# A change to a kernel

A Trainium2 kernel in Tile for eight cores. Each change is traced through the code before it is run; then its result is given, and at the end why.

## The inputs

From the reference program:

~~~python
D_MODEL = 2048
BATCH = 1
SEQ = 256
DEPTH = 2
N_MIXERS = 2
N_HEADS = 16
HEAD_DIM = D_MODEL // N_HEADS
DSA_KV_HEADS = 4
DSA_GROUP = N_HEADS // DSA_KV_HEADS
IDX_HEADS = 16
IDX_DIM = 128
TOPK_MAX = 256
Q_BLOCK = 128
D_FF = 5632
CONV_WIDTH = 3
ROPE_THETA = 10000.0
NORM_EPS = 1e-6
N_A_LAYERS = (DEPTH + 1) // 2
N_B_LAYERS = DEPTH // 2
DSA_Q_COLS = N_HEADS * HEAD_DIM
DSA_KV_COLS = DSA_KV_HEADS * HEAD_DIM
DSA_QI_COLS = IDX_HEADS * IDX_DIM
DSA_KI_COLS = IDX_DIM
DSA_WI_COLS = IDX_HEADS
DSA_IN_COLS = DSA_Q_COLS + 2 * DSA_KV_COLS + DSA_QI_COLS + DSA_KI_COLS + DSA_WI_COLS
kernel_name = "hybrid_stickbreaking_dsa_convffn"
_drawn_inputs = setup_float32
def setup_float32(seed: int = 0) -> dict:
    key = jax.random.key(0)
    ks = jax.random.split(key, 16)
    f32 = jnp.float32
    def nrm(k, shape, fan_in):
        return jax.random.normal(k, shape, f32) * (fan_in ** -0.5)
    def gain(k, shape):
        return 1.0 + 0.02 * jax.random.normal(k, shape, f32)
    return {
        "x": jax.random.normal(ks[0], (BATCH, SEQ, D_MODEL), f32),
        "attn_norm_g": gain(ks[1], (DEPTH, D_MODEL)),
        "ffn_norm_g": gain(ks[2], (DEPTH, D_MODEL)),
        "sb_w_qkv": nrm(ks[3], (N_A_LAYERS, D_MODEL, 3 * N_HEADS * HEAD_DIM), D_MODEL),
        "sb_w_o": nrm(ks[4], (N_A_LAYERS, N_HEADS * HEAD_DIM, D_MODEL), N_HEADS * HEAD_DIM),
        "dsa_w_in": nrm(ks[5], (N_B_LAYERS, D_MODEL, DSA_IN_COLS), D_MODEL),
        "dsa_q_norm_g": gain(ks[6], (N_B_LAYERS, HEAD_DIM)),
        "dsa_k_norm_g": gain(ks[7], (N_B_LAYERS, HEAD_DIM)),
        "dsa_ik_norm_g": gain(ks[8], (N_B_LAYERS, IDX_DIM)),
        "dsa_w_o": nrm(ks[9], (N_B_LAYERS, N_HEADS * HEAD_DIM, D_MODEL), N_HEADS * HEAD_DIM),
        "ffn_w_up": nrm(ks[10], (DEPTH, D_MODEL, 2 * D_FF), D_MODEL),
        "ffn_conv_w": nrm(ks[11], (DEPTH, CONV_WIDTH, 2 * D_FF), CONV_WIDTH),
        "ffn_conv_b": 0.01 * jax.random.normal(ks[12], (DEPTH, 2 * D_FF), f32),
        "ffn_w_down": nrm(ks[13], (DEPTH, D_FF, D_MODEL), D_FF),
    }
def setup_float32(seed=0):
    import zlib
    import numpy as np
    out = dict(_drawn_inputs(seed))
    spreads = {}
    factors = {'dsa_q_norm_g': 8.0, 'dsa_k_norm_g': 8.0, 'dsa_ik_norm_g': 3.512, 'ffn_conv_b': 3.808}
    for name, (base, spread) in spreads.items():
        noise = np.random.default_rng([zlib.crc32(name.encode()), seed]).standard_normal(out[name].shape)
        drawn = base * np.exp(spread * noise) if base else spread * noise
        out[name] = __import__('jax').numpy.asarray(drawn.astype(out[name].dtype))
    for name, factor in factors.items():
        out[name] = (out[name] * factor).astype(out[name].dtype)
    return out
def setup_inputs():
    return {k: jnp.asarray(v).astype(jnp.bfloat16) for k, v in setup_float32(0).items()}
~~~

## The kernel

This version passes the check below. Parts that the changes do not touch are left out, as marked.

~~~python
import math
import numpy as np
import concourse.bass as bass
from concourse import mybir
F32 = mybir.dt.float32
BF = mybir.dt.bfloat16
FP = mybir.dt.float16
ALU = mybir.AluOpType
ACT = mybir.ActivationFunctionType
AX = mybir.AxisListType
G = [list(range(8))]
AGB = 4
K1 = 5
EPS = 1e-6
NEG = -1.0e30
SC = 1.0 / math.sqrt(128.0)
def input_shard_spec():
    eight = ("core_a", "core_b", "hbm")
    return {
        "sb_w_o": (None, None, eight),
        "dsa_w_o": (None, None, eight),
        "ffn_w_down": (None, None, eight),
    }
def _consts():
# ... lines 25 to 33 left out
    c, s = np.cos(ang), np.sin(ang)
    cos = np.concatenate([c, c], 0)
    sin = np.concatenate([-s, s], 0)
    return np.concatenate([ident, ones, low, strict, nstrict, causal, cos, sin], 1).astype(np.float32)
def kernel(tc, ins, outs):
    nc = tc.nc
    out = outs[0]
    pid = nc.sync.partition_id()
    cst_d = nc.inline_tensor(_consts(), name="cst_tab")
    own_d = nc.inline_tensor(np.eye(8, dtype=np.float32), name="own_tab")
    idb_d = nc.inline_tensor(np.eye(128, dtype=np.float32).astype(mybir.dt.np(BF)), name="idb_tab")
    from contextlib import ExitStack
    es = ExitStack()
    with es:
        wp = es.enter_context(tc.sbuf_pool(name="wp", bufs=1))
        cp = es.enter_context(tc.sbuf_pool(name="cp", bufs=1))
        ap_ = es.enter_context(tc.sbuf_pool(name="ap", bufs=1))
        pp = es.enter_context(tc.psum_pool(name="pp", bufs=1))
        es.enter_context(tc.manual_schedule())
        def bank(name):
            return pp.tile([128, 512], F32, name=name, tag="mm", bufs=5)
        def small(name, dt=F32):
            return pp.tile([128, 2048 // mybir.dt.size(dt)], dt, name=name, tag="sm", bufs=3)
        nc.scalar.preload_act_table_set("natural_log_exp_and_others")
        x_d = ins["x"][0]
        xt = [ap_.tile([128, 2048], BF, name=f"xt{t}", tag="four", bufs=2) for t in range(2)]
        gst = cp.tile([25, 128], BF, name="gst")
        cst = cp.tile([128, 8 * 128 + 256], F32, name="cst")
        idb = cp.tile([128, 128], BF, name="idb")
        wqkv_d = ins["sb_w_qkv"][0]
        wbig = wp.tile([128, 16, 768], BF, name="wqkv", tag="win", bufs=1)
        def lqkv(j, eng):
            eng.dma_start(
                out=wbig[:, :, j * 256 : (j + 1) * 256],
                in_=wqkv_d[:, bass.ds(pid * 256 + j * 2048, 256)].rearrange("(k p) c -> p k c", p=128),
            )
        nc.scalar.dma_start(out=gst[0:16, :], in_=ins["attn_norm_g"][0].rearrange("(r p) -> r p", p=128))
        nc.scalar.dma_start(out=idb[:], in_=idb_d[:, :])
        nc.scalar.dma_start(out=cst[:, 0:256], in_=cst_d[:, 0:256])
        nc.sync.dma_start(out=xt[0][:], in_=x_d[0:128, :])
        lqkv(0, nc.sync)
        nc.sync.dma_start(out=xt[1][:], in_=x_d[128:256, :])
        lqkv(1, nc.sync)
        nc.sync.dma_start(out=cst[:, 256:1280], in_=cst_d[:, 256:1280])
        lqkv(2, nc.sync)
        xo_t = ap_.tile([128, 2, 256], BF, name="xo_t", tag="k1", bufs=K1)
        nc.sync.dma_start(out=xo_t[:], in_=x_d[:, bass.ds(pid * 256, 256)].rearrange("(b p) f -> p b f", p=128))
        def load_wo(name, eng):
            w = wp.tile([128, 16, 256], BF, name=name, tag="wo", bufs=1)
            eng.dma_start(out=w[:], in_=ins[name][0].rearrange("(k p) c -> p k c", p=128))
            return w
        wo0 = load_wo("sb_w_o", nc.sync)
        for n, r0 in (("attn_norm_g", 16), ("ffn_norm_g", 18)):
            l = 1 if n == "attn_norm_g" else 0
            nc.sync.dma_start(out=gst[r0 : r0 + 2, :], in_=ins[n][l, bass.ds(pid * 256, 256)].rearrange("(r p) -> r p", p=128))
        nc.sync.dma_start(out=gst[20:22, :], in_=ins["ffn_norm_g"][1, bass.ds(pid * 256, 256)].rearrange("(r p) -> r p", p=128))
        for r, n in ((22, "dsa_q_norm_g"), (23, "dsa_k_norm_g"), (24, "dsa_ik_norm_g")):
            nc.sync.dma_start(out=gst[r : r + 1, :], in_=ins[n][0:1, :])
        cstg = ap_.tile([11, 8, 128], BF, name="cstg", tag="t2", bufs=4)
        cw, cb = ins["ffn_conv_w"], ins["ffn_conv_b"]
        for half in range(2):
            off = pid * 704 + half * 5632
            nc.sync.dma_start(
                out=cstg[half * 5 : half * 5 + 5, 0:6, :],
                in_=cw[:, :, bass.ds(off, 640)].rearrange("l j (i p) -> i (l j) p", p=128),
            )
            nc.sync.dma_start(
                out=cstg[half * 5 : half * 5 + 5, 6:8, :],
                in_=cb[:, bass.ds(off, 640)].rearrange("l (i p) -> i l p", p=128),
            )
            nc.sync.dma_start(
                out=cstg[10:11, 0:6, half * 64 : half * 64 + 64],
                in_=cw[:, :, bass.ds(off + 640, 64)].rearrange("l j (i p) -> i (l j) p", p=64),
            )
            nc.sync.dma_start(
                out=cstg[10:11, 6:8, half * 64 : half * 64 + 64],
                in_=cb[:, bass.ds(off + 640, 64)].rearrange("l (i p) -> i l p", p=64),
            )
        pida = nc.scalar.partition_id()
        def load_up(l):
            w = wp.tile([128, 16, 1408], BF, name=f"up{l}", tag="up", bufs=1)
# ... lines 115 to 120 left out
            def chunk(c, half):
                if half == 0:
                    part(c * 352, 0, c * 352, 352)
                elif c == 0:
                    part(768, 1, 0, 352)
                else:
                    part(1120, 1, 352, 288)
                    part(704, 1, 640, 64)
            return w, [lambda c=c, h=h: chunk(c, h) for c in range(2) for h in range(2)]
        def load_down(l):
            d = ins["ffn_w_down"][l].rearrange("(r q) c -> r q c", q=704)
            w = wp.tile([128, 8, 5, 256], BF, name=f"dn{l}", tag="dn", bufs=1)
            m = wp.tile([128, 8, 256], BF, name=f"dnm{l}", tag="dnm", bufs=1)
            def chunk(c):
                if c < 4:
                    for r in (2 * c, 2 * c + 1):
                        nc.scalar.dma_start(out=w[:, r], in_=d[r, 0:640, :].rearrange("(i p) c -> p i c", p=128))
                else:
                    for u in range(2):
                        nc.scalar.dma_start(out=m[u * 64 : u * 64 + 64], in_=d[:, 640:704, :].rearrange("r p c -> p r c"))
            return (w, m), [lambda c=c: chunk(c) for c in range(5)]
        ident = cst[:, 0:128]
        ones = cst[:, 128:256]
# ... lines 144 to 149 left out
        epst = cp.tile([128, 1], F32, name="epst")
        nc.gpsimd.memset(epst[:], EPS)
        mine = cp.tile([128, 8], F32, name="mine")
        nc.sync.dma_start(out=mine[:], in_=own_d[bass.ds(pid, 1), :].to_broadcast([128, 8]))
        lneps = cp.tile([128, 1], F32, name="lneps")
        nc.gpsimd.memset(lneps[:], math.log(EPS))
        idh = cp.tile([128, 128], FP, name="idh")
        nc.vector.tensor_copy(idh[:], ident)
        gp = cp.tile([128, 25], F32, name="gp")
        tps = small("gtp", BF)
        nc.tensor.transpose(tps[:, 0:16], gst[0:16, :], idb[0:16, 0:16])
        nc.vector.tensor_copy(gp[:, 0:16], tps[:, 0:16])
        def at(shape, dt, name, tag, bufs):
            return ap_.tile(shape, dt, name=name, tag=tag, bufs=bufs)
        def exchange(dst, src, prep, tb, ns=4200):
            with tc.collective(replica_groups=G, shared_outs=[dst], sems=1, stream=tb) as cc:
                (recv,) = cc.sems
                prep()
                inc = cc.remote_dma_broadcast_einops(dst, src, remote_sem=recv, repeat="R p f -> S p R f")
                cc.wait_inc(recv, inc, acquire=[dst], expected_ns=ns)
        def mms(ps, pairs, start=True, stop=True):
            n = len(pairs)
            for i, (l, r) in enumerate(pairs):
                nc.tensor.matmul(ps, l, r, start=start and i == 0, stop=stop and i == n - 1)
        def split(dst_hi, dst_lo, src):
            nc.scalar.copy(dst_hi, src)
            nc.vector.tensor_tensor(dst_lo, src, dst_hi, ALU.subtract)
        def bcast_rstd(rs, name):
            dg = at([128, 128], F32, f"dg_{name}", "dg", 2)
            nc.vector.tensor_scalar(dg[:], ident, rs, None, ALU.mult)
            ps = small(f"bcp_{name}")
            nc.tensor.matmul(ps[:, 0:128], ones, dg[:], start=True, stop=True)
            bc = at([128, 128], F32, f"bc_{name}", "bc", 3)
            nc.vector.tensor_copy(bc[:], ps[:, 0:128])
            return bc
        def rstd_col(ss, name):
            rs = at([128, 1], F32, f"rs_{name}", "rs", 4)
            nc.scalar.activation(rs[:], ss, ACT.Ln, bias=epst[:], scale=1.0 / 2048.0)
            nc.scalar.activation(rs[:], rs[:], ACT.Exp, scale=-0.5)
            return rs
        def go(g, n=1):
            for _ in range(n):
                next(g)
        def fin(g):
            for _ in g:
                pass
# ... lines 196 to 199 left out
        def enter_t(tb, q):
            ps = small(f"xtp{tb}{q}", BF)
            xps[tb, q] = ps
            for i in range(4):
                k = q * 4 + i
                nc.tensor.transpose(ps[:, i * 128 : (i + 1) * 128], xt[tb][:, k * 128 : (k + 1) * 128], idb[:])
        def enter_e(tb, q):
# ... lines 207 to 212 left out
            for i in range(4):
# ... lines 214 to 216 left out
                )
        def enter_s(tb):
            ss = at([128, 1], F32, f"ss0_{tb}", "ss", 2)
            junk = at([128, 2048], BF, f"junk{tb}", "ag", AGB)
            nc.scalar.activation(junk[:], xt[tb][:], ACT.Square, accum_out=ss[:])
            rc0[tb] = rstd_col(ss[:], f"l0{tb}")
        def enter_bc(tb):
            bc0[tb] = bcast_rstd(rc0[tb][:], f"l0{tb}")
        gsw = cp.tile([128, 3], F32, name="gsw")
        tabc = cp.tile([128, 2, 2, 2, 128], FP, name="tabc")
        tabi = cp.tile([128, 2, 2, 128], F32, name="tabi")
        cvp = cp.tile([128, 8, 12], F32, name="cvp")
# ... lines 229 to 262 left out
        def qk0(tb, w):
            h = h0[tb]
            ps = bank(f"qk{w}ps{tb}")
            for j in range(2):
                c0 = w * 256 + j * 128
                mms(ps[:, j * 128 : (j + 1) * 128], [(wbig[:, k, c0 : c0 + 128], h[:, pr, k, :]) for pr, k in rhs0])
            if bc0[tb] is None:
                enter_bc(tb)
            q32 = at([128, 2, 128], F32, f"q32_{tb}{w}", "k1", K1)
            ps3 = ps[:, 0:256].rearrange("p (a b) -> p a b", a=2)
            nc.vector.scalar_tensor_tensor(q32[:], ps3, SC if w == 0 else 1.0, bc3(bc0[tb][:], 2), ALU.mult, ALU.mult)
            t = at([128, 2, 2, 128], FP, f"qk{tb}{w}", "qk", 4)
            split(t[:, 0], t[:, 1], q32[:])
            qk[tb][w] = t
# ... lines 277 to 284 left out
        O = [None, None]
        def attn0(tb):
            nst = tb + 1
            W = nst * 128
            def t2(name):
                return at([128, 2, 256], F32, f"{name}{tb}", "t2", 4)
            zp = bank(f"z{tb}")
            z = zp[:, 0 : 2 * W].rearrange("p (h s) -> p h s", h=2)
            for hh in range(2):
                for st in range(nst):
                    mms(
                        z[:, hh, st * 128 : st * 128 + 128],
                        [(qk[st][1][:, a, hh, :], qk[tb][0][:, b, hh, :]) for a, b in P3],
                    )
            az = t2("az")
            e = az
            dsl = slice(tb * 128, tb * 128 + 128)
            nc.scalar.activation(az[:, :, 0:W], z, ACT.Abs)
            nc.scalar.activation(e[:, :, 0:W], az[:, :, 0:W], ACT.Exp, scale=-1.0)
            nc.scalar.activation(e[:, :, 0:W], e[:, :, 0:W], ACT.Ln, bias=1.0)
            sp = t2("sp")
            nc.vector.scalar_tensor_tensor(sp[:, :, 0:W], z, 0.0, e[:, :, 0:W], ALU.max, ALU.add)
            nc.vector.tensor_tensor(sp[:, :, dsl], sp[:, :, dsl], bc3(strict, 2), ALU.mult)
            la = t2("la")
            nc.scalar.copy(la[:, :, 0:W], z)
            nc.vector.tensor_tensor(la[:, :, dsl], la[:, :, dsl], bc3(nstrict, 2), ALU.add)
            yield
            ctp = bank(f"ct{tb}")
            ct = ctp[:, 0 : 2 * W].rearrange("p (h s) -> p h s", h=2)
            for st in range(nst):
                prs = [(low, sp[:, :, st * 128 : st * 128 + 128])]
                if st < tb:
                    prs.append((ones, sp[:, :, dsl]))
                mms(ct[:, :, st * 128 : st * 128 + 128], prs)
            a = at([128, 2, 2, 256], FP, f"a{tb}", "t2", 4)
            for hh in range(2):
                nc.vector.tensor_tensor(la[:, hh, 0:W], la[:, hh, 0:W], ct[:, hh, :], ALU.subtract)
                nc.scalar.activation(la[:, hh, 0:W], la[:, hh, 0:W], ACT.Exp)
                nc.scalar.copy(a[:, 0, hh, 0:W], la[:, hh, 0:W])
            for hh in range(2):
                nc.vector.tensor_tensor(a[:, 1, hh, 0:W], la[:, hh, 0:W], a[:, 0, hh, 0:W], ALU.subtract)
            yield
            op = bank(f"o{tb}")
            for hh in range(2):
                mms(
                    op[:, hh * 128 : hh * 128 + 128],
                    [
                        (vv[st][:, x_, hh * 128 : hh * 128 + 128], a[:, y_, hh, st * 128 : st * 128 + 128])
                        for st in range(nst)
                        for x_, y_ in P3
                    ],
                )
            pay = at([128, 512], FP, f"opay{tb}", "k1", K1)
            ev = at([128, 8, 512], FP, f"oev{tb}", "ag", AGB)
            exchange(ev[:], pay[:], lambda: split(pay[:, 0:256], pay[:, 256:512], op[:, 0:256]), tb)
            O[tb] = lambda k, pr: ev[:, k // 2, pr * 256 + (k % 2) * 128 : pr * 256 + (k % 2) * 128 + 128]
            yield
        def wo(tb, w, npr, name):
            ps = [bank(f"wo_{name}{f}") for f in range(2)]
            for f in range(2):
                mms(
                    ps[f][:, 0:128],
                    [(w[:, k, f * 128 : f * 128 + 128], O[tb](k, pr)) for k in range(16) for pr in range(npr)],
                )
            return [p[:, 0:128] for p in ps]
        def send_x(parts, gcol, tb, name, pair, mid=None):
            xn = xown[tb]
            nf = 512 if pair else 256
            pay = at([128, nf // 2 + 1], F32, f"xpay_{name}", "xpay", 2)
            p16 = pay[:].bitcast(FP)
            ev = at([128, 8, nf // 2 + 1], F32, f"xev_{name}", "ag" if pair else "four", AGB if pair else 2)
            sq = at([128, 2, 128], F32, f"sq_{name}", "k1", K1)
            def prep():
                for f in range(2):
                    nc.vector.tensor_tensor(xn[:, f, :], parts[f], xown[tb][:, f, :], ALU.add)
                    nc.scalar.activation(sq[:, f, :], xn[:, f, :], ACT.Square)
                for f in range(2):
                    hi = p16[:, f * 128 : f * 128 + 128]
                    g = gp[:, gcol + f : gcol + f + 1]
                    nc.scalar.activation(hi, xn[:, f, :], ACT.Copy, scale=g)
                    if pair:
                        nc.vector.scalar_tensor_tensor(p16[:, 256 + f * 128 : 384 + f * 128], xn[:, f, :], g, hi, ALU.mult, ALU.subtract)
                if mid is not None:
                    mid()
                ps = small(f"ssp_{name}")
                mms(ps[:, 0:1], [(sq[:, f, :], ones[:, 0:1]) for f in range(2)])
                nc.vector.tensor_copy(pay[:, nf // 2 : nf // 2 + 1], ps[:, 0:1])
            exchange(ev[:], pay[:], prep, tb)
            e16 = ev[:].rearrange("p r f -> p (r f)").bitcast(FP)
            st_ = nf + 2
            def acc(k, pr):
                o = (k // 2) * st_ + pr * 256 + (k % 2) * 128
                return e16[:, o : o + 128]
            R = {"acc": acc}
            def recv():
                ss = at([128, 1], F32, f"ss_{name}", "ss", 2)
                nc.vector.tensor_reduce(ss[:], ev[:, :, nf // 2], AX.X, ALU.add)
                R["rs"] = rstd_col(ss[:], name)
            def recv_bc():
                R["bc"] = bcast_rstd(R["rs"][:], name)
            R["recv"], R["recv_bc"] = recv, recv_bc
            return R
        halos = [cp.tile([128, 11, 2], F32, name="halo0")]
        halo1 = cp.tile([128, 11, 2], FP, name="halo1")
        HB = {0: 0, 1: 1, 5: 2, 6: 3, 2: 4, 3: 5, 7: 6, 8: 7, 10: 8, 4: 9, 9: 10}
        ncb = cp.tile([128, 11], F32, name="ncb")
        PIECES = [((0, 1), (5, 2), (3, 4)), ((0, 1), (2, 3), (5, 4))]
        def ffn_up(l, tb, R, ws, npr, res):
# ... lines 393 to 402 left out
            def slot(i):
                if i == 5 or i == 2:
                    return 1, int(i == 2)
                return (0 if i < 2 else 2), (i in (1, 4)) * npr
# ... lines 407 to 411 left out
            def at_unit(q, fn):
                later.setdefault(q, []).append(fn)
            def stage1(q, last):
# ... lines 415 to 427 left out
                else:
                    nc.scalar.activation(c[:], ut[:, 2:130], ACT.Identity, bias=bias, scale=w(2))
                cv[j] = c
                at_unit(q + 1, lambda: stage2(q, j, ut, c, w))
            def stage2(q, j, ut, c, w):
                nc.vector.scalar_tensor_tensor(c[:], ut[:, 1:129], w(1), c[:], ALU.mult, ALU.add)
                nc.vector.scalar_tensor_tensor(c[:], ut[:, 0:128], w(0), c[:], ALU.mult, ALU.add)
                if j < 5:
                    gate(j, c[:], 128)
                elif j < 10:
                    glu(q, j - 5, cv[j][:], 128)
                else:
                    gate(5, c[0:64, :], 64)
                    vs = at([64, 128], F32, f"vs{l}{tb}", "lo", 1)
                    nc.scalar.copy(vs[:], c[64:128, :])
                    at_unit(q + 2, lambda: glu(q + 1, 5, vs[:], 64))
            def gate(i, g, np_):
                s = at([128, 128], F32, f"s{l}{tb}{i}", "sl", 3)
                se = s[0:np_, :]
                nc.scalar.activation(se, g, ACT.Exp, scale=-1.0)
                nc.scalar.activation(se, se, ACT.Ln, bias=1.0)
                nc.scalar.activation(se, se, ACT.Exp, scale=-1.0)
                sg[i] = (s, g)
            def glu(q, i, v, np_):
                s, g = sg.pop(i)
                se = s[0:np_, :]
                p, s0 = piece(i)
                nc.vector.tensor_tensor(se, se, g, ALU.mult)
                if npr == 1 and np_ == 128:
                    nc.vector.tensor_tensor(p[:, s0, :], se, v, ALU.mult)
                else:
                    nc.vector.tensor_tensor(se, se, v, ALU.mult)
                    nc.scalar.copy(p[0:np_, s0, :], se)
                    at_unit(q + 2, lambda: low_part(i, s, p, s0, np_))
                if i in (1, 2):
                    at_unit(q + 2, lambda: gather(i - 1, lambda: None))
            def low_part(i, s, p, s0, np_):
                if np_ == 128:
                    nc.vector.tensor_tensor(p[:, s0 + 1, :], s[:], p[:, s0, :], ALU.subtract)
                else:
                    nc.vector.tensor_tensor(s[0:64, :], s[0:64, :], p[0:64, s0, :], ALU.subtract)
                    nc.scalar.copy(p[64:128, s0, :], s[0:64, :])
            def gather(pi, prep):
                n = 2 * npr if pi != 1 else npr + 1
                t = piece(PIECES[l][pi][0])[0]
                ev = at([128, 8, n, 128], FP, f"pv{l}{tb}{pi}", "ag", AGB)
                exchange(ev[:].rearrange("p r s t -> p r (s t)"), t[:, 0:n, :].rearrange("p s t -> p (s t)"), prep, tb)
                res.append((ev, n))
            def vec(q):
                if q == 0:
# ... lines 478 to 485 left out
            for q, j in enumerate(order):
                pso = bank(f"up{l}{tb}{q}")[:, 0:128]
                psb[j] = pso
                mms(pso, [(lhs(k, j), acc(k, pr)) for k in range(16) for pr in range(npr)])
                if q < 10:
                    vec(q)
                    yield
            def prep():
                vec(10)
                for q in range(11, 15):
                    for fn in later.pop(q, []):
                        fn()
            gather(2, prep)
            yield
        dgw = cp.tile([128, 11, 3, 128], FP, name="dgw")
        def diag(j):
            for x in range(3):
                nc.scalar.activation(dgw[:, j, x, :], ident, ACT.Copy, scale=cvp[:, 3 + x, j : j + 1])
        class Up1:
# ... lines 505 to 507 left out
            def slot(self, i):
                pi = 0 if i < 2 else (1 if i < 4 else 2)
                if pi not in self.src:
                    self.src[pi] = at([128, 2, 128], FP, f"pd{self.tb}{pi}", "pc", 2)
                return self.src[pi], ({5: 0, 4: 1}[i] if pi == 2 else i % 2)
            def mm(self, G):
                acc, ws = self.R["acc"], self.ws
                ps = bank(f"up1{self.tb}{G[0]}")
                for n, j in enumerate(G):
                    o = 640 if j == 10 else (j // 5) * 768 + (j % 5) * 128
                    mms(ps[:, n * 128 : n * 128 + 128], [(ws[:, k, o : o + 128], acc(k, 0)) for k in range(16)])
                return ps
            def ev(self, G, ps):
                n, tb = len(G), self.tb
                ut = at([128, 4, 130], FP, f"ug{tb}{G[0]}", "ug", 4)
                bc = bc3(self.R["bc"][:], n)
                nc.vector.tensor_tensor(
                    ut[:, 0:n, 2:130], ps[:, 0 : n * 128].rearrange("p (a b) -> p a b", a=n), bc, ALU.mult
                )
                st = HB[G[1]] - HB[G[0]] if n > 1 else 1
                h = halo1[:, HB[G[0]] : HB[G[0]] + (n - 1) * st + 1 : st, :]
                if tb == 0:
                    nc.vector.memset(ut[:, 0:n, 0:2], 0.0)
                    nc.vector.tensor_copy(h, ut[:, 0:n, 128:130])
                else:
                    nc.vector.tensor_copy(ut[:, 0:n, 0:2], h)
                return ut
            def cv(self, G, ut):
                c = small(f"cv1{self.tb}{G[0]}")
                for n, j in enumerate(G):
                    mms(c[:, n * 128 : n * 128 + 128], [(dgw[:, j, x, :], ut[:, n, x : x + 128]) for x in range(3)])
                return c
            def gate(self, G, c, sg):
                ng = sum(1 for j in G if j < 5 or j == 10)
                if ng == 0:
                    return
                s = at([128, 2, 128], F32, f"sg{self.tb}{G[0]}", "t2", 4)
                m = 64 if G[0] == 10 and ng == 1 else 128
                for n in range(ng):
                    j = G[n]
                    mj = 64 if j == 10 else 128
                    nc.scalar.activation(s[0:mj, n, :], c[0:mj, n * 128 : n * 128 + 128], ACT.Exp, bias=ncb[0:mj, j : j + 1], scale=-1.0)
                    if mj == 64 and ng > 1:
                        nc.scalar.copy(s[64:128, n, :], ident[64:128, :])
                nc.scalar.activation(s[0:m, 0:ng, :], s[0:m, 0:ng, :], ACT.Ln, bias=1.0)
                nc.scalar.activation(s[0:m, 0:ng, :], s[0:m, 0:ng, :], ACT.Exp, scale=-1.0)
                for n in range(ng):
                    j = G[n]
                    mj = 64 if j == 10 else 128
                    nc.vector.scalar_tensor_tensor(
                        s[0:mj, n, :], c[0:mj, n * 128 : n * 128 + 128], cvp[0:mj, 7, j : j + 1], s[0:mj, n, :], ALU.add, ALU.mult
                    )
                    sg[5 if j == 10 else j] = s[0:mj, n, :]
                    if j == 10:
                        vs = at([64, 128], F32, f"vs1{self.tb}", "lo", 1)
                        nc.scalar.activation(vs[:], c[64:128, n * 128 : n * 128 + 128], ACT.Identity, bias=cvp[64:128, 7, 10:11])
                        p, s0 = self.slot(5)
                        nc.vector.tensor_tensor(s[0:64, n, :], s[0:64, n, :], vs[:], ALU.mult)
                        nc.scalar.copy(p[0:64, s0, :], s[0:64, n, :])
                        nc.vector.tensor_tensor(s[0:64, n, :], s[0:64, n, :], p[0:64, s0, :], ALU.subtract)
                        nc.scalar.copy(p[64:128, s0, :], s[0:64, n, :])
            def val(self, G, c, sg):
                for n, j in enumerate(G):
                    if 5 <= j < 10:
                        p, s0 = self.slot(j - 5)
                        nc.vector.scalar_tensor_tensor(
                            p[:, s0, :], c[:, n * 128 : n * 128 + 128], cvp[:, 7, j : j + 1], sg.pop(j - 5), ALU.add, ALU.mult
                        )
            def gather(self, pi, prep):
                ev = at([128, 8, 2, 128], FP, f"pv1{self.tb}{pi}", "ag", AGB)
                t = self.src[pi]
                exchange(ev[:].rearrange("p r s t -> p r (s t)"), t[:].rearrange("p s t -> p (s t)"), prep, self.tb, 3000)
                self.res.append((ev, 2))
        def up1_packed(U):
            groups = [[0, 1, 5, 6], [2, 3, 7, 8], [10, 4, 9]]
            ps = []
            for G in groups:
                ps.append(U.mm(G))
                yield
            U.R["recv"]()
            U.R["recv_bc"]()
            for pi, G in enumerate(groups):
                ut = U.ev(G, ps[pi])
                c = U.cv(G, ut)
                U.slot(PIECES[1][pi][0])
                def prep():
                    sg = {}
                    U.gate(G, c, sg)
                    U.val(G, c, sg)
                U.gather(pi, prep)
                yield
        def up1_stream(U):
            groups = [[0, 5], [1, 6], [2, 7], [3, 8], [10], [4], [9]]
            send = {1: 0, 3: 1}
            sg = {}
            prev = None
            def rest(G, ps):
                ut = U.ev(G, ps)
                c = U.cv(G, ut)
                U.gate(G, c, sg)
                U.val(G, c, sg)
            for n, G in enumerate(groups):
                ps = U.mm(G)
                if n == 0:
                    U.R["recv"]()
                    U.R["recv_bc"]()
                if prev is not None:
                    rest(*prev)
                    if n - 1 in send:
                        U.gather(send[n - 1], lambda: None)
                prev = (G, ps)
                if n < len(groups) - 1:
                    yield
            U.gather(2, lambda: rest(*prev))
            yield
        def wslots(l, pi, r, npr):
            w, m = DN[l]
            out_ = []
            sl = 0
            for i in PIECES[l][pi]:
                if i == 5:
                    out_.append((sl, m[:, r, :]))
                    sl += 1
                else:
                    for pr in range(npr):
                        out_.append((sl, w[:, r, i, :]))
                        sl += 1
            return out_
        def down0(tb, res, parts):
            ps = [bank(f"dn{tb}{f}") for f in range(2)]
            for pi in range(3):
                ev, n = res[pi]
                for f in range(2):
                    mms(
                        ps[f][:, 0:128],
                        [
                            (w[:, f * 128 : f * 128 + 128], ev[:, r, s, :])
                            for r in range(8)
                            for s, w in wslots(0, pi, r, 2)
                        ],
                        start=pi == 0,
                        stop=pi == 2,
                    )
                    if pi == 2:
                        parts.append(ps[f][:, 0:128])
                yield
        qi, ki, wic = [None, None], [None, None], [None, None]
        q1, k1, v1 = [[None, None], [None, None]], [None, None], [None, None]
        def swap_rope(ps, tb, slot, name):
# ... lines 657 to 659 left out
            t1 = at([128, 128], F32, f"t1_{name}", "r5", 4)
            if slot is None:
                ct_, st_ = cosT[:, tb * 128 : tb * 128 + 128], sinT[:, tb * 128 : tb * 128 + 128]
            else:
                ct_, st_ = tabi[:, tb, 0, :], tabi[:, tb, 1, :]
            nc.vector.tensor_tensor(t1[:], ps, ct_, ALU.mult)
            nc.vector.tensor_tensor(sw[:], sw[:], st_, ALU.mult)
            nc.vector.tensor_tensor(t1[:], t1[:], sw[:], ALU.add)
            return t1
        def head_sq(ps, name):
            sq = at([128, 128], F32, f"hsq_{name}", "r5", 4)
            nc.scalar.activation(sq[:], ps, ACT.Square)
            return sq
        def head_rms(sq, n, R, r):
            sp_ = small("hss")
            nc.tensor.matmul(sp_[:, 0 : n * 128], ones, sq, start=True, stop=True)
            e2 = R["e2"][:] if n == 1 else bc3(R["e2"][:], n)
            sp3 = sp_[:, 0 : n * 128]
            if n > 1:
# ... lines 679 to 681 left out
            nc.scalar.activation(r, r, ACT.Exp, scale=-0.5)
            return r
        kp2 = [(k, pr) for k in range(16) for pr in range(2)]
        def idx(tb, R, pay_out):
            acc = R["acc"]
            nst = tb + 1
            W = nst * 128
            psw = small(f"wi{tb}")
            mms(psw[:, 0:16], [(acc(k, pr), win[:, k, 384:400]) for k, pr in kp2])
            wc = at([128, 2], F32, f"wic{tb}", "wi", 2)
            wm = at([128, 2, 8], F32, f"wim{tb}", "wim", 2)
            nc.vector.tensor_tensor(wm[:], psw[:, 0:16].rearrange("p (r h) -> p h r", h=2), mine[:].unsqueeze(1).to_broadcast([128, 2, 8]), ALU.mult)
            nc.vector.tensor_reduce(wc[:], wm[:], AX.X, ALU.add)
            ps = bank(f"ip{tb}")
            pk = ps[:, 0:128]
            mms(pk, [(win[:, k, 256:384], acc(k, pr)) for k, pr in kp2])
            R["recv"]()
            R["recv_bc"]()
            e2 = at([128, 128], F32, f"e2_{tb}", "b2", 2)
            nc.scalar.activation(e2[:], R["bc"][:], ACT.Ln)
            nc.scalar.activation(e2[:], e2[:], ACT.Exp, bias=lneps[:], scale=-2.0)
            R["e2"] = e2
            sq = head_sq(pk, f"i{tb}")
            rr = swap_rope(pk, tb, 2, f"i{tb}")
            yield
            t = at([128, 2, 2, 128], FP, f"qi{tb}", "qk", 4)
            kt = at([128, 2, 128], FP, f"ki{tb}", "ki", 2)
            ki[tb] = kt
            r = at([128, 2, 256], F32, f"rl{tb}", "t2", 4)
            for hh in range(2):
                p = bank(f"iq{tb}{hh}")[:, 0:128]
                mms(p, [(win[:, k, hh * 128 : hh * 128 + 128], acc(k, pr)) for k, pr in kp2])
                if hh == 0:
                    hr = head_rms(sq[:], 1, R, at([128, 128], F32, f"hr_i{tb}", "r5", 4)[:])
                    nc.vector.tensor_tensor(rr[:], rr[:], hr, ALU.mult)
                    split(kt[:, 0, :], kt[:, 1, :], rr[:])
                    yield
                rq = swap_rope(p, tb, None, f"q{tb}{hh}")
                split(t[:, 0, hh, :], t[:, 1, hh, :], rq[:])
            yield
            def score(hh):
                lg = bank(f"lg{tb}{hh}")
                for st in range(nst):
                    o = st * 128
                    mms(lg[:, o : o + 128], [(t[:, a, hh, :], ki[st][:, b, :]) for a, b in P3])
                return lg
            pay = at([128, 256], F32, f"scp{tb}", "k1", K1)
            ev = at([128, 8, W], F32, f"sev{tb}", "ag", AGB)
            def prep():
                for hh in range(2):
                    lg = score(hh)
                    nc.scalar.activation(r[:, hh, 0:W], lg[:, 0:W], ACT.Relu)
                nc.vector.tensor_scalar(pay[:, 0:W], r[:, 0, 0:W], wc[:, 0:1], None, ALU.mult)
                nc.vector.scalar_tensor_tensor(pay[:, 0:W], r[:, 1, 0:W], wc[:, 1:2], pay[:, 0:W], ALU.mult, ALU.add)
            exchange(ev[:], pay[:, 0:W], prep, tb)
            pay_out.append(ev)
            yield
        SB = [None, None]
        def topk(tb, ev):
            W = (tb + 1) * 128
            sc = at([128, 256], F32, f"sc{tb}", "k1", K1)
            s_ = sc[:, 0:W]
            nc.vector.tensor_reduce(s_, ev[:].rearrange("p r f -> p f r"), AX.X, ALU.add)
            dsl = slice(tb * 128, tb * 128 + 128)
            nc.vector.tensor_tensor(sc[:, dsl], sc[:, dsl], causal, ALU.add)
            yield
            wk = at([128, 256], F32, f"wk{tb}", "k1", K1)
            m8 = at([128, 8], F32, f"m8_{tb}", "m8", 2)
            cur = sc
            for it in range(8):
                nc.vector.max(m8[:], cur[:, 0:W])
                if it < 7:
                    nc.vector.match_replace(wk[:, 0:W], m8[:], cur[:, 0:W], -3.0e38)
                    cur = wk
                yield
            th = at([128, 1], F32, f"th{tb}", "th", 2)
            nc.vector.tensor_scalar(th[:], m8[:, 7:8], -1.0e29, None, ALU.max)
            sb = at([128, 256], F32, f"sb{tb}", "v0", 2)
            nc.vector.tensor_scalar(sb[:, 0:W], s_, th[:], NEG, ALU.is_lt, ALU.mult)
            SB[tb] = sb
            yield
        def vproj1(tb, R):
            ps = bank(f"v1p{tb}")
            mms(ps[:, 0:128], [(R["acc"](k, 0), win[:, k, 400:528]) for k in range(16)])
            v = at([128, 128], FP, f"v1_{tb}", "v1", 2)
            nc.scalar.activation(v[:], ps[:, 0:128], ACT.Copy, scale=R["rs"][:])
            v1[tb] = v
        def qkproj1(tb, R):
            ps = bank(f"qp{tb}")
            for n, c0 in enumerate((528, 656, 784)):
                mms(ps[:, n * 128 : n * 128 + 128], [(win[:, k, c0 : c0 + 128], R["acc"](k, 0)) for k in range(16)])
                yield
            p3 = ps[:, 0:384].rearrange("p (a b) -> p a b", a=3)
            t3 = lambda nm: at([128, 3, 128], F32, f"{nm}_q{tb}", "t2", 4)
            sq, sw, t1 = t3("sq"), t3("sw"), t3("t1")
            nc.scalar.activation(sq[:], p3, ACT.Square)
            nc.scalar.copy(sw[0:64], p3[64:128])
            nc.scalar.copy(sw[64:128], p3[0:64])
            for cs, (dst, src) in enumerate(((t1, p3), (sw, sw[:]))):
                nc.vector.tensor_tensor(dst[:, 0:2, :], src[:, 0:2, :], bc3(tabc[:, tb, 0, cs, :], 2), ALU.mult)
                nc.vector.tensor_tensor(dst[:, 2, :], src[:, 2, :], tabc[:, tb, 1, cs, :], ALU.mult)
            yield
            hr = t3("hr")
            head_rms(sq[:].rearrange("p a b -> p (a b)"), 3, R, hr[:])
            nc.vector.tensor_tensor(t1[:], t1[:], sw[:], ALU.add)
            t = at([128, 3, 128], FP, f"qk1_{tb}", "q1", 2)
            nc.vector.tensor_tensor(t[:], t1[:], hr[:], ALU.mult)
            q1[tb] = [t[:, 0, :], t[:, 1, :]]
            k1[tb] = t[:, 2, :]
            yield
        def attn1(tb):
            nst = tb + 1
            W = nst * 128
            ps = small(f"s1{tb}")
            s3 = ps[:, 0 : 2 * W].rearrange("p (h s) -> p h s", h=2)
            for hh in range(2):
                for st in range(nst):
                    nc.tensor.matmul(s3[:, hh, st * 128 : st * 128 + 128], q1[tb][hh], k1[st], start=True, stop=True)
            yield
            sb = SB[tb]
            sm = at([128, 2, 256], F32, f"sm{tb}", "t2", 4)
            mx = at([128, 6], F32, f"mx{tb}", "mx", 2)
            p = at([128, 2, 256], FP, f"p{tb}", "k1", K1)
            rc = at([128, 2], F32, f"rcp{tb}", "rcp", 2)
            dg = at([128, 2, 128], FP, f"pdg{tb}", "pdg", 1)
            for hh in range(2):
                nc.vector.tensor_tensor(sm[:, hh, 0:W], s3[:, hh, :], sb[:, 0:W], ALU.add)
                nc.vector.tensor_reduce(mx[:, hh : hh + 1], sm[:, hh, 0:W], AX.X, ALU.max)
                nc.vector.tensor_scalar(mx[:, 2 + hh : 3 + hh], mx[:, hh : hh + 1], -SC, None, ALU.mult)
                nc.scalar.activation(
                    p[:, hh, 0:W], sm[:, hh, 0:W], ACT.Exp, bias=mx[:, 2 + hh : 3 + hh], scale=SC, accum_out=mx[:, 4 + hh : 5 + hh]
                )
            for hh in range(2):
                nc.vector.reciprocal(rc[:, hh : hh + 1], mx[:, 4 + hh : 5 + hh])
                nc.vector.tensor_scalar(dg[:, hh, :], idh[:], rc[:, hh : hh + 1], None, ALU.mult)
            yield
            pt = at([128, 2, 256], FP, f"pt{tb}", "k1", K1)
            op = small(f"o1{tb}")
            tp = [small(f"ptp{tb}{hh}") for hh in range(2)]
            pay = at([128, 256], FP, f"op1{tb}", "k1", K1)
            ev = at([128, 8, 256], FP, f"oe1{tb}", "ag", AGB)
            def prep():
                for hh in range(2):
                    for st in range(nst):
                        o = st * 128
                        nc.tensor.matmul(tp[hh][:, o : o + 128], p[:, hh, st * 128 : st * 128 + 128], dg[:, hh, :], start=True, stop=True)
                    (nc.scalar.copy if hh == 0 else nc.vector.tensor_copy)(pt[:, hh, 0:W], tp[hh][:, 0:W])
                for hh in range(2):
                    o = hh * 128
                    mms(op[:, o : o + 128], [(v1[st][:], pt[:, hh, st * 128 : st * 128 + 128]) for st in range(nst)])
                nc.scalar.copy(pay[:], op[:, 0:256])
            exchange(ev[:], pay[:], prep, tb, 3500)
            O[tb] = lambda k, pr: ev[:, k // 2, (k % 2) * 128 : (k % 2) * 128 + 128]
            yield
        def down1(tb, res):
            ps = bank(f"fd{tb}")
            for pi in range(3):
                ev, n = res[pi]
                mms(
                    ps[:, 0:256],
                    [(ev[:, r, s, :], w) for r in range(8) for s, w in wslots(1, pi, r, 1)],
                    start=pi == 0,
                    stop=pi == 2,
                )
                if pi == 0:
                    for f in range(2):
                        nc.tensor.matmul(ps[:, f * 128 : f * 128 + 128], xown[tb][:, f, :], ident, start=False, stop=False)
                yield
            yo = at([128, 256], BF, f"yo{tb}", "yo", 2)
            ya = at([128, 8, 256], BF, f"ya{tb}", "ag", AGB)
            exchange(ya[:], yo[:], lambda: nc.scalar.copy(yo[:], ps[:, 0:256]), tb, 3000)
            nc.sync.dma_start(out=out[0, tb * 128 : (tb + 1) * 128, :].rearrange("p (r f) -> p r f", r=8), in_=ya[:])
            yield
        DN = [None, None]
        for q in range(3):
            enter_t(0, q)
        for q in range(4):
            enter_e(0, q)
            if q == 0:
                enter_t(0, 3)
        enter_s(0)
        qk0(0, 0)
        qk0(0, 1)
        A, B = attn0(0), attn0(1)
        for q in range(3):
            enter_t(1, q)
        go(A)
        for q in range(3):
            enter_e(1, q)
        up0, lu0 = load_up(0)
        DN[0], ld0 = load_down(0)
        lu0[0]()
        v0(0)
        enter_t(1, 3)
        enter_e(1, 3)
        go(A)
        lu0[1]()
        enter_s(1)
        qk0(1, 0)
        go(A)
        qk0(1, 1)
        params()
        go(B)
        lu0[2]()
        pw = wo(0, wo0, 2, "l00")
        RA = send_x(pw, 18, 0, "f00", True)
        go(B)
        v0(1)
        go(B)
        wi_d = ins["dsa_w_in"][0]
        win = wp.tile([128, 16, 912], BF, name="win1", tag="win", bufs=1)
        kva = nc.scalar.snap(pida // 2)
        def lwin(dst0, n, off):
            nc.scalar.dma_start(out=win[:, :, dst0 : dst0 + n], in_=wi_d[:, bass.ds(off, n)].rearrange("(k p) c -> p k c", p=128))
        def lki():
            nc.scalar.dma_start(out=win[:, :, 256:400], in_=wi_d[:, 5120:5264].rearrange("(k p) c -> p k c", p=128))
        lw = [
            lki,
            lambda: lwin(0, 256, pida * 256 + 3072),
            lambda: lwin(400, 128, kva * 128 + 2560),
            lambda: lwin(784, 128, kva * 128 + 2048),
            lambda: lwin(528, 256, pida * 256),
        ]
        resA, resB = [], []
        UA = ffn_up(0, 0, RA, up0, 2, resA)
        go(UA, 2)
        lu0[3]()
        go(UA, 2)
        pw = wo(1, wo0, 2, "l01")
        RB = send_x(pw, 18, 1, "f01", True)
        for c in range(5):
            go(UA)
            ld0[c]()
            diag(2 * c)
            diag(2 * c + 1)
        diag(10)
        fin(UA)
        UB = ffn_up(0, 1, RB, up0, 2, resB)
        pA, pB = [], []
        DA = down0(0, resA, pA)
        go(DA)
        go(UB)
        go(DA)
        lw[0]()
        go(DA)
        XA = send_x(pA, 16, 0, "a10", True, mid=lambda: go(UB))
        lw[1]()
        go(UB)
        go(UB)
        lw[2]()
        go(UB)
        lw[3]()
        go(UB)
        evA, evB = [], []
        IA = idx(0, XA, evA)
        go(IA)
        lw[4]()
        go(UB)
        go(IA)
        wo1 = load_wo("dsa_w_o", nc.scalar)
        go(UB)
        go(IA)
        go(UB)
        go(UB)
        go(IA)
        fin(UB)
        up1, lu1 = load_up(1)
        DB = down0(1, resB, pB)
        go(DB)
        fin(topk(0, evA[0]))
        go(DB)
        go(DB)
        DN[1], ld1 = load_down(1)
        XB = send_x(pB, 16, 1, "a11", True)
        vproj1(0, XA)
        QA = qkproj1(0, XA)
        go(QA, 4)
        lu1[0]()
        lu1[1]()
        IB = idx(1, XB, evB)
        S = attn1(0)
        go(IB)
        go(IB)
        fin(QA)
        go(S)
        go(IB)
        lu1[2]()
        vproj1(1, XB)
        go(IB)
        QB = qkproj1(1, XB)
        go(QB, 3)
        go(S)
        go(QB)
        go(S)
        fin(QB)
        lu1[3]()
        TB = topk(1, evB[0])
        go(TB, 3)
        pw = wo(0, wo1, 1, "l10")
        R1 = send_x(pw, 20, 0, "f10", False)
        for c in range(5):
            ld1[c]()
        SBn = attn1(1)
        go(SBn)
        fin(TB)
        res1A, res1B = [], []
        V1 = up1_packed(Up1(0, R1, up1, res1A))
        go(V1, 3)
        go(SBn)
        go(SBn)
        go(V1)
        pw = wo(1, wo1, 1, "l11")
        R2 = send_x(pw, 20, 1, "f11", False)
        fin(V1)
        D1 = down1(0, res1A)
        go(D1)
        V2 = up1_stream(Up1(1, R2, up1, res1B))
        go(V2, 2)
        go(D1)
        go(V2, 3)
        fin(V2)
        fin(D1)
        fin(down1(1, res1B))
~~~

## The check

Each version is built for the chip and then run in the instruction-level simulator with its race detector on. The run must end, and the outputs must be finite and agree with the reference within bounds. A version can fail by a data race, a semaphore race, a deadlock, NaN or inf, wrong values, a read of memory that it has not written, or a refusal by the build. The simulator fills memory that was never written with NaN and refuses most reads of bytes that still belong to an earlier tile. Tile gives a tile its slot at its first write; tiles of one tag take their slots in the order in which the code first writes them, while other ready work may be reordered; a deadlock over slots is found when the kernel is built. The race detector takes semaphore waits and drains, with what follows from them, as order. Queue order serves between TensorE's matmuls and transposes, except in the row-tile case below; on another engine it does not order a compute instruction's write after an earlier compute instruction's read, whatever the distance. It also counts as data races, when nothing orders them, two engines on one PSUM bank and 32-partition quadrant, reads included; two matmuls from different row tiles of one tiling mode into one bank and quadrant; and two Pool instructions in which different Q7 cores both read or both write the same 16 partitions, the cores being counted from each operand's start partition. A wait on an engine's compute instruction covers its earlier compute instructions. Most reads of SBUF or PSUM bytes last written under another tensor's name are refused, padding included.

## Change 1, to the kernel above

~~~diff
--- before.py
+++ after.py
@@ -55,6 +55,11 @@
         def small(name, dt=F32):
             return pp.tile([128, 2048 // mybir.dt.size(dt)], dt, name=name, tag="sm", bufs=3)
         nc.scalar.preload_act_table_set("natural_log_exp_and_others")
+        wz = cp.tile([128, 128], BF, name="wz")
+        nc.gpsimd.memset(wz[:], 0.0)
+        wps = bank("warm")
+        for i in range(30):
+            nc.tensor.matmul(wps[:, 0:128], wz[:], wz[:], start=True, stop=True)
         x_d = ins["x"][0]
         xt = [ap_.tile([128, 2048], BF, name=f"xt{t}", tag="four", bufs=2) for t in range(2)]
         gst = cp.tile([25, 128], BF, name="gst")
@@ -72,8 +77,8 @@
         nc.scalar.dma_start(out=cst[:, 0:256], in_=cst_d[:, 0:256])
         nc.sync.dma_start(out=xt[0][:], in_=x_d[0:128, :])
         lqkv(0, nc.sync)
+        lqkv(1, nc.sync)
         nc.sync.dma_start(out=xt[1][:], in_=x_d[128:256, :])
-        lqkv(1, nc.sync)
         nc.sync.dma_start(out=cst[:, 256:1280], in_=cst_d[:, 256:1280])
         lqkv(2, nc.sync)
         xo_t = ap_.tile([128, 2, 256], BF, name="xo_t", tag="k1", bufs=K1)
@@ -537,7 +542,7 @@
                 for n, j in enumerate(G):
                     mms(c[:, n * 128 : n * 128 + 128], [(dgw[:, j, x, :], ut[:, n, x : x + 128]) for x in range(3)])
                 return c
-            def gate(self, G, c, sg):
+            def gate(self, G, c):
                 ng = sum(1 for j in G if j < 5 or j == 10)
                 if ng == 0:
                     return
@@ -551,6 +556,9 @@
                         nc.scalar.copy(s[64:128, n, :], ident[64:128, :])
                 nc.scalar.activation(s[0:m, 0:ng, :], s[0:m, 0:ng, :], ACT.Ln, bias=1.0)
                 nc.scalar.activation(s[0:m, 0:ng, :], s[0:m, 0:ng, :], ACT.Exp, scale=-1.0)
+                return s
+            def gate2(self, G, c, s, sg):
+                ng = sum(1 for j in G if j < 5 or j == 10)
                 for n in range(ng):
                     j = G[n]
                     mj = 64 if j == 10 else 128
@@ -586,39 +594,50 @@
                 yield
             U.R["recv"]()
             U.R["recv_bc"]()
+            yield
+            uts = [U.ev(G, p) for G, p in zip(groups, ps)]
+            cs = [U.cv(G, ut) for G, ut in zip(groups, uts)]
+            yield
+            ss = [U.gate(G, c) for G, c in zip(groups, cs)]
             for pi, G in enumerate(groups):
-                ut = U.ev(G, ps[pi])
-                c = U.cv(G, ut)
                 U.slot(PIECES[1][pi][0])
                 def prep():
                     sg = {}
-                    U.gate(G, c, sg)
-                    U.val(G, c, sg)
+                    U.gate2(G, cs[pi], ss[pi], sg)
+                    U.val(G, cs[pi], sg)
                 U.gather(pi, prep)
-                yield
+            yield
         def up1_stream(U):
             groups = [[0, 5], [1, 6], [2, 7], [3, 8], [10], [4], [9]]
             send = {1: 0, 3: 1}
             sg = {}
-            prev = None
-            def rest(G, ps):
-                ut = U.ev(G, ps)
-                c = U.cv(G, ut)
-                U.gate(G, c, sg)
-                U.val(G, c, sg)
+            N = len(groups)
+            ps, cs, ss = {}, {}, {}
+            def front(n):
+                ut = U.ev(groups[n], ps[n])
+                cs[n] = U.cv(groups[n], ut)
+                ss[n] = U.gate(groups[n], cs[n])
+            def back(n):
+                U.gate2(groups[n], cs[n], ss[n], sg)
+                U.val(groups[n], cs[n], sg)
+                if n in send:
+                    U.gather(send[n], lambda: None)
             for n, G in enumerate(groups):
-                ps = U.mm(G)
+                ps[n] = U.mm(G)
                 if n == 0:
                     U.R["recv"]()
                     U.R["recv_bc"]()
-                if prev is not None:
-                    rest(*prev)
-                    if n - 1 in send:
-                        U.gather(send[n - 1], lambda: None)
-                prev = (G, ps)
-                if n < len(groups) - 1:
+                if n >= 1:
+                    front(n - 1)
+                if n >= 2:
+                    back(n - 2)
+                if n < N - 1:
                     yield
-            U.gather(2, lambda: rest(*prev))
+            def prep():
+                front(N - 1)
+                back(N - 2)
+                back(N - 1)
+            U.gather(2, prep)
             yield
         def wslots(l, pi, r, npr):
             w, m = DN[l]
@@ -860,6 +879,7 @@
             if q == 0:
                 enter_t(0, 3)
         enter_s(0)
+        enter_s(1)
         qk0(0, 0)
         qk0(0, 1)
         A, B = attn0(0), attn0(1)
@@ -876,7 +896,6 @@
         enter_e(1, 3)
         go(A)
         lu0[1]()
-        enter_s(1)
         qk0(1, 0)
         go(A)
         qk0(1, 1)
@@ -912,14 +931,13 @@
         for c in range(5):
             go(UA)
             ld0[c]()
-            diag(2 * c)
-            diag(2 * c + 1)
-        diag(10)
         fin(UA)
         UB = ffn_up(0, 1, RB, up0, 2, resB)
         pA, pB = [], []
         DA = down0(0, resA, pA)
         go(DA)
+        for j in range(5):
+            diag(j)
         go(UB)
         go(DA)
         lw[0]()
@@ -927,20 +945,26 @@
         XA = send_x(pA, 16, 0, "a10", True, mid=lambda: go(UB))
         lw[1]()
         go(UB)
+        diag(5)
         go(UB)
         lw[2]()
+        diag(6)
         go(UB)
         lw[3]()
+        diag(7)
         go(UB)
         evA, evB = [], []
         IA = idx(0, XA, evA)
         go(IA)
         lw[4]()
+        diag(8)
         go(UB)
         go(IA)
         wo1 = load_wo("dsa_w_o", nc.scalar)
+        diag(9)
         go(UB)
         go(IA)
+        diag(10)
         go(UB)
         go(UB)
         go(IA)
@@ -950,55 +974,52 @@
         go(DB)
         fin(topk(0, evA[0]))
         go(DB)
+        vproj1(0, XA)
+        QA = qkproj1(0, XA)
+        go(QA, 3)
         go(DB)
         DN[1], ld1 = load_down(1)
         XB = send_x(pB, 16, 1, "a11", True)
-        vproj1(0, XA)
-        QA = qkproj1(0, XA)
-        go(QA, 4)
+        fin(QA)
         lu1[0]()
+        S = attn1(0)
+        go(S, 2)
         lu1[1]()
+        go(S)
         IB = idx(1, XB, evB)
-        S = attn1(0)
+        go(IB)
+        lu1[2]()
         go(IB)
         go(IB)
-        fin(QA)
-        go(S)
+        pw = wo(0, wo1, 1, "l10")
         go(IB)
-        lu1[2]()
+        R1 = send_x(pw, 20, 0, "f10", False)
         vproj1(1, XB)
-        go(IB)
         QB = qkproj1(1, XB)
-        go(QB, 3)
-        go(S)
-        go(QB)
-        go(S)
         fin(QB)
         lu1[3]()
         TB = topk(1, evB[0])
         go(TB, 3)
-        pw = wo(0, wo1, 1, "l10")
-        R1 = send_x(pw, 20, 0, "f10", False)
         for c in range(5):
             ld1[c]()
         SBn = attn1(1)
         go(SBn)
-        fin(TB)
         res1A, res1B = [], []
         V1 = up1_packed(Up1(0, R1, up1, res1A))
         go(V1, 3)
+        fin(TB)
         go(SBn)
         go(SBn)
-        go(V1)
+        go(V1, 2)
         pw = wo(1, wo1, 1, "l11")
         R2 = send_x(pw, 20, 1, "f11", False)
         fin(V1)
         D1 = down1(0, res1A)
-        go(D1)
         V2 = up1_stream(Up1(1, R2, up1, res1B))
         go(V2, 2)
         go(D1)
-        go(V2, 3)
+        go(V2, 2)
+        go(D1)
         fin(V2)
         fin(D1)
         fin(down1(1, res1B))
~~~

### Trace

1. The hunks, in order.
   - `wz` (cp, 128x128 BF), a Pool memset, one `bank("warm")` (tag mm, 5 slots), 30 matmuls.
   - The loads `lqkv(1)` and `xt[1]` swap places.
   - `gate` is cut into `gate` (Exp/Ln/Exp, returns `s`) and `gate2`.
   - `up1_packed`: new yields; all three `ev`, all three `cv` (tag sm, 3 slots), then all gates, then three gathers.
   - `up1_stream`: `front`/`back` pipeline.
   - `enter_s(1)` moves up (tags ss, ag, rs).
   - `diag(j)` calls are spread over UB (writes `dgw`).
   - The main sequence is reordered: QA, S, `wo(0)`, R1, TB, V1, D1, V2.

2. Warm-up. `nc.gpsimd.memset(wz[:], 0.0)` writes all 128x128 elements before `nc.tensor.matmul(wps[:, 0:128], wz[:], wz[:], ...)`. Both operands are BF in SBUF and the output is 128 fp32 columns of one PSUM bank. Pool writes only SBUF. Nothing reads `wps`, so its slot goes free after the 30th matmul. `wz` adds 256 bytes per partition. This is closed by the memset line.

3. Load swap and `enter_s(1)`. The swapped loads write disjoint tiles, `wbig` and `xt[1]`. `enter_s(1)` needs `xt[1]`, loaded above it, and `epst`, memset earlier. Slots: ss has 2 and uses `ss0_0`, `ss0_1`; rs has 4; ag has 4 and holds two junk tiles. No sm tile is written by `enter_s`. `qk0(1, 0)` still comes after `enter_e(1, 3)`. It closes.

4. `diag`. Does every j in 0..10 get written before `cv` reads `dgw`? The loop gives 0..4, then 5, 6, 7, 8, 9 and 10 singly, all before `fin(UB)`; the first `U.cv` comes much later. `cvp` is filled by `params()`, partly left out, whose call precedes. Closed by the eleven calls.

5. `gate`/`gate2`. For `G=[9]`, ng = 0: `gate` returns None and `gate2` runs `range(0)`, so None is never indexed. For `[10,4,9]`, ng = 2, m = 128, and the copy from `ident[64:128, :]` still fills rows 64..127 of the first half before the Ln. `sg` is per prep in the packed form, and j=4 and j=9 sit in one group. In the stream, `sg[4]` is set by `back(5)` and popped by `back(6)`. No unwritten read arises here.

6. `up1_stream` slots. n=0: mm(0), and `recv_bc` takes one sm tile. n=1: `front(0)` writes c0. n=2: `front(1)` writes c1, then `back(0)` ends c0. n=3: c2, then `back(1)`. At the end: `front(6)` writes c6 while c5 lives, then both backs run. At most two c tiles are open, against 3 slots. Tag t2 holds two or three `s` against 4; ug two against 4. It closes.

7. Tag ag around V2 and D1. After `fin(V1)`, three pv10 tiles are open. `go(V2,2)` sends nothing, `go(D1)` ends piece 0, and `go(V2,2)` reaches n=3, where `back(1)` sends one: three open. `go(D1)` ends piece 1. `fin(V2)` sends two more: piece 2 plus three is 4, the limit. `fin(D1)` then reads piece 2 before `ya0` is written. Closed by `go(D1)` standing between.

8. The moved middle. `QA` needs `R["e2"]`, set in IA's first segment. `S` reads `SB[0]`, set by `fin(topk(0, ...))`. `wo(0, wo1, ...)` reads `O[0]`, set by S's third go. `fin(TB)` sets `SB[1]` before SBn's second go reads it. mm banks at `go(QA,3)`: two `dn1` plus `qp0` make 3 of 5. All closed by position.

9. `up1_packed` in the main sequence. `go(V1,3)` passes the three `mm` yields, with three mm banks. Then SBn finishes: tp0, tp1 and op use all three sm slots but are consumed in its own prep. `go(V1,2)` goes through `recv`/`recv_bc` (one sm tile, consumed by `nc.vector.tensor_copy(bc[:], ps[:, 0:128])`) and through `cs = [U.cv(G, ut) ...]`. Each `cv` takes `small(f"cv1...")`. Three groups, `bufs=3`: all sm slots now belong to cs[0], cs[1], cs[2].

10. What comes next in code order? `pw = wo(1, wo1, 1, "l11")` takes two free mm banks. Then `send_x(..., "f11", False)` runs its prep: `ps = small(f"ssp_{name}")`, written by `mms(ps[:, 0:1], ...)`. That is a fourth sm tile with none of the three ended.

11. Who ends a cs tile? Group 0's readers are `gate` (ScalarE `Exp` on c), `gate2` (VectorE `ALU.add, ALU.mult` on c) and `val` (VectorE on c). All are issued by `fin(V1)`, after `send_x`. Before the change, each `c` got its `gate` and `val` in the same segment as its `cv`, so at most one was open at this point.

12. Does the cycle close, or can the readers run first? Inside `send_x`, `nc.vector.tensor_copy(pay[:, nf // 2 : ...], ps[:, 0:1])` needs the ssp matmul. On VectorE this copy stands before every `gate2` and `val` of V1 in code order, and the Trainium skill states that VectorE is strict FIFO. With code order kept, as `tc.manual_schedule()` suggests, the copy waits for the ssp matmul, the matmul for a free sm slot, and the slot for `val`, queued behind the copy. That is a closed ring. ScalarE can run the gates, but that ends no cs tile.

13. Could reordering save it? Nothing in `gate2` depends on ssp, so a scheduler free to move it ahead of the copy would break the ring. The printed order elsewhere keeps sm within three: three `enter_t`, then `enter_e(0,0)`, then `enter_t(0, 3)`. That care fits a kept order, though it does not prove it.

14. Forecast. Operands, indices and the other tags hold. The fault met first is the sm slot of `ssp_f11`: three `cv1` tiles occupy all slots, and their last readers follow the VectorE copy that needs ssp. Under the manual schedule this is a slot deadlock that the build would find. What remains open is whether the builder lets `gate2` overtake.

Verdict before the run: it deadlocks (chance of passing: 27 in 100).

### Result

The version deadlocked.

~~~text
concourse.bass_interp.DeadlockException: Deadlock detected!
Tile ssp_f11_3569 (needed by I-3570, InstMatmult from kernel.py::178) is waiting for a slot of tag 'sm' of pool 'pp' (bufs=3); all of that tag's slots are held by cv100_3488, cv1010_3514, cv102_3501.
If the tiles on a line above must be live at the same time, raise bufs= for their tag or give some of them another tag.
Core 0, ins I-3571, InstMatmult from kernel.py::178 deadlocked waiting for instruction I-3570, InstMatmult from kernel.py::178 to start in instruction I-3571
Core 0, ins I-3572, InstTensorCopy from kernel.py::376 deadlocked waiting for instruction I-3571, InstMatmult from kernel.py::178 to complete in instruction I-3572
Core 0, ins I-3573, InstRemoteDMABroadcastHostgenTriggerAnt from kernel.py::173 deadlocked waiting for instruction I-3572, InstTensorCopy from kernel.py::376 to complete in instruction I-3573
Core 0, ins I-3574, InstRemoteWaitInc from kernel.py::174 deadlocked waiting for instruction I-3573, InstRemoteDMABroadcastHostgenTriggerAnt from kernel.py::173 to complete in instruction I-3574
Core 0, ins I-3593, InstRemoteDMABroadcastHostgenTriggerAnt from kernel.py::170 deadlocked waiting for instruction I-3574, InstRemoteWaitInc from kernel.py::174 to start in instruction I-3593
Core 0, ins I-3594, InstRegisterAlu from kernel.py::170 deadlocked waiting for instruction I-3593, InstRemoteDMABroadcastHostgenTriggerAnt from kernel.py::170 to start in instruction I-3594
Core 0, ins I-3595, InstTensorScalarPtr from kernel.py::565 deadlocked waiting for instruction I-3572, InstTensorCopy from kernel.py::376 to start in instruction I-3595
Core 0, ins I-3596, InstTensorScalarPtr from kernel.py::565 deadlocked waiting for instruction I-3595, InstTensorScalarPtr from kernel.py::565 to start in instruction I-3596
Core 0, ins I-3597, InstTensorScalarPtr from kernel.py::581 deadlocked waiting for instruction I-3595, InstTensorScalarPtr from kernel.py::565 to complete in instruct
~~~

## Trying a fix

Steps 9 to 12 found this ring. Tile ssp_f11_3569 needs one of 3 'sm' slots, held by cv100_3488, cv102_3501 and cv1010_3514; copy I-3572 waits for it, and gate reader I-3595 waits behind I-3572. The tail is cut. The repair postpones the convolutions until after the send.

~~~diff
--- before.py
+++ after.py
@@ -1011,5 +1011,5 @@
         go(SBn)
         go(SBn)
-        go(V1, 2)
+        go(V1)
         pw = wo(1, wo1, 1, "l11")
         R2 = send_x(pw, 20, 1, "f11", False)
~~~

The single step stops after recv_bc, whose sm tile is already copied out. The ssp_f11 tile then takes a free slot and is read before fin(V1) writes three cv1 tiles. The three up1 banks plus two wo_l11 banks fill all five mm slots exactly, and eight PSUM banks leave no more. Three ug tiles fit four slots, three gate tiles fit four, and ag peaks at four. A race hidden behind the build fault remains possible. Chance of passing: 84 in 100.

The patched version passed the check.

The run confirms that `go(V1)` removes the slot ring and that the check names nothing behind it; it ran in the simulator, not on a chip. This cures the fault. Given up is the part of the change that put the three `ev` and `cv` ahead of `wo(1, ...)` and `R2`. Moving only the `cs` line below the next `yield` in `up1_packed`, with `go(V1, 2)` kept, would keep `ev` early; no run tried that.

## Why change 1 failed

The message shows both the rule and the count of three slots: a tile waits at its first write until a slot of its tag is free, and the VectorE order written is kept. Before the change each packed group ran `cv`, gate and `val` between two yields, so no `cv1` tile was open when `send_x` wrote its own `sm` tile.

On a chip. The build stops while the instructions are being ordered, so no program exists and nothing reaches a chip.

The trace in hindsight. Steps 9 to 12 decided it. Step 6 says tag t2 "holds two or three `s`"; run trip by trip, `back(n-2)` ends the older one each time, so it is two at most. Its "ug two" is also one too many in the written order: `front` writes `ut` and calls `cv`, its last reader, before the next `ut` is written. The conclusion there holds.

Steps 12 and 13 left open whether `gate2` could overtake the copy. The result settles that doubt: it does not. Step 4 rested on the partly left-out `params()`. No second fault showed, and the patched version keeps every other line of change 1.

To carry over. When a generator is split so that several PSUM tiles of one tag stay open across a yield, count that tag's slots against every tile first written before the generator resumes, and check whether their last readers are queued behind an instruction that needs the new tile.
